# A change to a kernel

A Trainium2 kernel in raw Bass. Each change is traced through the code before it is run; then its result is given, and at the end why.

## The inputs

From the reference program:

~~~python
D_MODEL = 1024
BATCH = 1
SEQ = 512
DEPTH = 1
D_G = D_MODEL // 4
N_GROUPS = 5
D_MIX = N_GROUPS * D_G
N_SUB = 4
HEAD_DIM = D_G // N_SUB
CONV_A = 3
CONV_D = 31
CHUNK = 128
POOL_WINDOWS = (2, 4, 8, 16)
MEM_LEN = 256
LN_EPS = 1e-5
DEEPNORM_ALPHA = (2.0 * DEPTH) ** 0.25
DEEPNORM_BETA = (8.0 * DEPTH) ** -0.25
SPLIT_SIZES = (D_G, D_G, D_G, D_G, D_G, D_G, D_G, D_G, D_G, D_MIX)
D_IN = sum(SPLIT_SIZES)
SPLIT_OFFSETS = tuple(int(o) for o in np.cumsum(SPLIT_SIZES)[:-1])
DEPTH_2 = 2
N_MIXERS = 2
N_MLSTM = (DEPTH_2 + 1) // 2
N_HGRN = DEPTH_2 // 2
CHUNK_2 = 64
M_HEADS = 8
M_DV = D_MODEL // M_HEADS
M_DQK = M_DV // 2
M_QK = M_HEADS * M_DQK
M_V = M_HEADS * M_DV
M_PROJ = 2 * M_QK + 2 * M_V + 2 * M_HEADS
CONV_K = 4
IGATE_CAP = 15.0
HG_EXPAND = 128
HG_HEADS = D_MODEL // HG_EXPAND
HG_DK = HG_EXPAND
HG_DV = D_MODEL // HG_HEADS
HG_PROJ = 2 * HG_HEADS * HG_DK + 2 * D_MODEL
D_FF = 2816
N_EXPERTS = 8
TOP_K = 2
D_FF_EXPERT = D_FF // 2
EPS = 1e-6
NEG = -1e30
def setup_inputs(seed=0):
    out = dict(first_inputs(seed))
    for name, value in second_inputs(seed + 1).items():
        if name != "x":
            out[name + "_2"] = value
    return out
def setup_inputs(seed=0):
    import zlib
    import numpy as np
    out = dict(_drawn_inputs(seed))
    spreads = {}
    factors = {'mem': 3.363,
     'sg_ln_g': 8.0,
     'sg_ln_b': 8.0,
     'sg_b': 4.582,
     'pool_scale': 3.612,
     'cc_dw_b': 8.0,
     'cc_ln_g': 6.406,
     'cc_ln_b': 6.761,
     'w_kv': 3.581,
     'norm1_w_2': 5.624,
     'norm2_w_2': 3.582,
     'final_norm_w_2': 8.894,
     'm_i_bias_2': 8.0,
     'm_conv_b_2': 55.938,
     'm_norm_w_2': 8.0,
     'h_norm_w_2': 8.0}
    for name, (base, spread) in spreads.items():
        noise = np.random.default_rng([zlib.crc32(name.encode()), seed]).standard_normal(out[name].shape)
        drawn = base * np.exp(spread * noise) if base else spread * noise
        out[name] = __import__('jax').numpy.asarray(drawn.astype(out[name].dtype))
    for name, factor in factors.items():
        out[name] = (out[name] * factor).astype(out[name].dtype)
    return out
~~~

## The kernel

This version passes the check below. Parts that the changes do not touch are left out, as marked.

~~~python
from contextlib import ExitStack
import concourse.bass as bass
from concourse import mybir
F32 = mybir.dt.float32
U32 = mybir.dt.uint32
ALU = mybir.AluOpType
ACT = mybir.ActivationFunctionType
AX = mybir.AxisListType.X
P = 128
S = 512
ST = S // P
D = 1024
KD = D // P
DG = 256
MEM = 256
TAPS_A, TAPS_D, TAPS_M = 3, 31, 4
HEADS = 8
FF = 2816
FFE = FF // 2
KF = FF // P
KE = FFE // P
EXPERTS = 8
ALPHA = 2.0 ** 0.25
SLOTS = 8
SLOT = 11 * P
BANKS = 4
BIG = 1e30
# ... lines 28 to 36 stand in the diff
          ("lb", 8), ("h_norm", 8), ("mi_b", 1), ("mf_b", 1)]
CONSTS = [("ident", P), ("tri", P), ("neg", P), ("restart", S), ("pinv", 32), ("pwin", 2), ("eps5", 1),
          ("eps6", 1), ("iota", EXPERTS), ("one", 1), ("before", P), ("first_row", EXPERTS), ("tok_id", ST)]
STREAM = [("kv", 4, KD), ("in", 28, KD), ("out", 8, 10), ("m_in", 24, KD), ("m_out", 8, KD),
          ("ffn_up", 2 * KF, KD), ("ffn_down", 16, KE), ("h_in", 32, KD), ("h_out", 8, KD)]
def columns(table):
    at, out = 0, {}
    for name, n in table:
        out[name] = (at, at + n)
        at += n
    return out, at
PCOL, NPAR = columns(PARAMS)
CCOL, NCST = columns(CONSTS)
class Link:
    def __init__(self, sem):
        self.sem, self.n = sem, 0
    def on(self, eng):
        def step(ins):
            self.n += 1
            ins.then_inc(self.sem, 1)
            eng.wait_ge(self.sem, self.n)
            return ins
        return step
class Stream:
    def __init__(self):
        self.uses, self.last, self.done = [0] * SLOTS, [0] * SLOTS, 0
    def place(self, n, kt, dram):
        plan = Plan()
        plan.n, plan.kt, plan.dram = n, kt, dram
        plan.done = self.done
        plan.uses = list(self.uses)
        plan.free = list(self.last)
        for b in range(n):
            self.uses[b % SLOTS] += 1
            self.last[b % SLOTS] = self.done + b + 1
        self.done += n
# ... lines 73 to 75 left out
def rows(i, n):
    return slice(i * n, (i + 1) * n)
class Chip:
    def __init__(self, nc, ctx):
        self.nc, self.ctx = nc, ctx
        sb = self.sb
        self.X = sb("x_res", [P, KD, S])
        self.HN = sb("x_norm", [P, KD, S])
        self.A = sb("act", [P, 32, S])
        self.W = sb("work", [P, 18, S])
        self.ring = sb("ring", [P, SLOTS, SLOT])
        self.par = sb("par", [P, NPAR])
        self.cst = sb("cst", [P, NCST])
        self.ones128 = sb("ones128", [P, P])
        self.ones256 = sb("ones256", [P, P])
        self.ones1024 = sb("ones1024", [P, P])
        self.ones = sb("ones", [P, P])
        self.lvl = sb("lvl", [P, 8, P], U32)
        self.sel = sb("sel", [HEADS, HEADS, P])
        self.sgw = sb("sgw", [P, 4, P])
        self.sgb = sb("sgb", [P, 2, P])
        self.plw = sb("plw", [P, 2, P])
        self.pw = sb("pw", [P, 2, DG])
        self.gw = sb("gw", [P, KD, 16])
        self.rw = sb("rw", [P, KD, EXPERTS])
# ... lines 101 to 108 stand in the diff
        self.d_rows = dram("normed_rows", (S, D))
        self.d_result = dram("expert_rows", (PASSES * ROWS, D))
        self.ps = ctx.enter_context(nc.psum_tensor("banks", [P, 8, S], F32))
        self.loaded = [self.sem(f"slot{s}_loaded") for s in range(SLOTS)]
        self.blocks_done = self.sem("blocks_done")
        self.evac = self.sem("blocks_out")
        self.vlink, self.alink, self.glink, self.plink = (Link(self.sem(n)) for n in
                                                          ("dve_step", "act_step", "pool_step", "pe_step"))
        self.norm_in, self.norm_mean, self.norm_cent, self.norm_sq, self.norm_var, self.norm_std = (
            self.sem(n) for n in ("norm_in", "norm_mean", "norm_centred", "norm_squared", "norm_var", "norm_std"))
        self.norms = self.means = self.waited = 0
        self.stored = self.sem("stored")
    def sb(self, name, shape, dt=F32):
        return self.ctx.enter_context(self.nc.sbuf_tensor("sb_" + name, shape, dt))
    def sem(self, name):
        return self.ctx.enter_context(self.nc.semaphore(name))
# ... lines 125 to 127 left out
    def c(self, name):
        a, b = CCOL[name]
        return self.cst[:, a:b]
def load_first(m, sp, plan):
    w = plan.kt * P
    for s in range(min(SLOTS, plan.n)):
        if plan.free[s]:
            sp.wait_ge(m.blocks_done, plan.free[s])
        sp.dma_start(m.ring[:, s, 0:w], plan.dram[s]).then_inc(m.loaded[s], 16)
def load_rest(m, sp, plan):
    w = plan.kt * P
    def load(b, s):
        sp.wait_ge(m.blocks_done, b + (plan.done + 1 - SLOTS))
        sp.dma_start(m.ring[:, s, 0:w], plan.dram[b]).then_inc(m.loaded[s], 16)
    turns = plan.n // SLOTS
    if turns > 1:
        with sp.Fori(1, turns) as i:
            for s in range(SLOTS):
                load(i * SLOTS + s, s)
    for b in range(max(turns, 1) * SLOTS, plan.n):
        load(b, b % SLOTS)
def product(m, pe, plan, block, loop=True, after=None):
    def one(b, s, use):
        pe.wait_ge(m.loaded[s], use * 16 + 16 * (plan.uses[s] + 1))
        out = b + (plan.done + 1 - BANKS)
        if not isinstance(out, int) or out > 0:
            pe.wait_ge(m.evac, out)
        block(m.ps[:, s % BANKS, :], m.ring[:, s, :]).then_inc(m.blocks_done, 1)
# ... lines 156 to 179 left out
class Norm:
    def __init__(self, m, v, ones, sq, std, eps, centred, waits=True, bank=4):
# ... lines 182 to 185 left out
        self.v, self.ones, self.sq, self.std, self.eps, self.bank = v, ones, sq, std, eps, bank
        self.n = v.shape[1]
    def pe(self, m, pe):
        bank, nt = m.ps[:, self.bank, :], self.n
# ... lines 190 to 196 left out
        bank = m.ps[:, self.bank + 1, :]
# ... lines 198 to 209 left out
    def root(self, m, act):
        act.wait_ge(m.norm_var, self.k)
        m.nc.scalar.activation(self.std, m.ps[:, self.bank + 1, :], ACT.Sqrt, bias=self.eps).then_inc(m.norm_std, 1)
    def dve(self, m, dve):
        if self.mean_k:
            dve.wait_ge(m.norm_mean, self.mean_k)
            mean = m.ps[:, self.bank, :].unsqueeze(1).broadcast_to([P, self.n, S])
            m.nc.vector.tensor_tensor(self.v, self.v, mean, ALU.subtract).then_inc(m.norm_cent, 1)
        dve.wait_ge(m.norm_std, self.k)
        m.vlink.on(dve)(m.nc.vector.reciprocal(self.std, self.std))
    def spread(self, n=None):
        return self.std.unsqueeze(1).broadcast_to([P, n or self.n, S])
def give(eng, ins, sem, count):
    ins.then_inc(sem, 1)
    eng.wait_ge(sem, count)
DA, DGT, XC, XA, BA, CA, V, U, Q, GATE = 0, 2, 4, 6, 8, 10, 12, 14, 16, 18
YA, YB, YC, YD, YE = 0, 2, 4, 6, 8
def stage_setup(m, a):
    nc = m.nc
    m.s_small, m.s_x, m.s_mem, m.s_gel, m.s_const = (m.sem(n) for n in ("small_loaded", "x_loaded", "mem_loaded",
                                                                        "table_loaded", "consts_set"))
    m.s_zero = m.sem("table_cleared")
    m.memT = m.W[:, 14:18, :].rearrange("p a (b c) -> p (a b) c", c=MEM)
    with nc.Block() as block:
        @block.sync
        def _(sp):
            sp.dma_start(m.memT, a["memT"]).then_inc(m.s_mem, 16)
            load_first(m, sp, m.plans["kv"])
            sp.dma_start(m.X[:], a["xT"]).then_inc(m.s_x, 16)
        @block.scalar
        def _(act):
# ... lines 241 to 248 left out
                              a["sgb"][h].partition_broadcast(64)).then_inc(m.s_small, 16)
            m.n_small = 16 * 16
            act.wait_ge(m.s_small, m.n_small)
            nc.scalar.activation(m.cond[:], m.p("c"), ACT.Silu).then_inc(m.alink.sem, 1)
            m.alink.n += 1
            act.wait_ge(m.alink.sem, m.alink.n)
        @block.vector
        def _(dve):
            step = m.vlink.on(dve)
            for t, v in ((m.ones128, 1 / P), (m.ones256, 1 / DG), (m.ones1024, 1 / D), (m.ones, 1.0)):
                step(nc.vector.memset(t[:], v))
        @block.gpsimd
        def _(pool):
# ... lines 262 to 270 stand in the diff
    sums = [m.HN[:, 2 * i:2 * i + 2, :].rearrange("p a c -> p (a c)") for i in range(2)]
    chunk_in, chunk_used = [m.sem(f"cond_loaded{i}") for i in range(CHUNKS)], m.sem("cond_used")
    acc_ready, acc_done = m.sem("cond_summed"), m.sem("cond_out")
    kv, inn, out = m.plans["kv"], m.plans["in"], m.plans["out"]
    m.kT, m.vm = A[:, 28, :].rearrange("p (j c) -> p j c", c=MEM), A[:, 29, :].rearrange("p (t c) -> p t c", c=DG)
    m.conv = W[:, 10:12, :]
    with nc.Block() as block:
        @block.sync
        def _(sp):
            load_first(m, sp, inn)
            load_rest(m, sp, inn)
            load_first(m, sp, out)
        @block.tensor
        def _(pe):
            pe.wait_ge(m.s_mem, 16)
            keys, values = by_features(m, m.memT, KD), by_tokens(m, m.memT, KD, 2)
            turn = iter((keys, keys, values, values))
            product(m, pe, kv, lambda bank, w: next(turn)(bank, w))
# ... lines 289 to 298 left out
            product(m, pe, inn, by_features(m, m.X, KD), loop=False, after=spread_sums)
        @block.gpsimd
        def _(pool):
            for n in range(2 * 6 * KD * D // COND):
# ... lines 303 to 306 left out
        def _(act):
            step = m.alink.on(act)
            for b in range(4):
                act.wait_ge(m.blocks_done, kv.done + b + 1)
                if b < 2:
                    nc.scalar.activation(m.kT[:, b, :], m.ps[:, b, 0:MEM], ACT.Copy).then_inc(m.evac, 1)
                else:
                    nc.scalar.activation(m.vm[:, :, rows(b - 2, P)],
                                         m.ps[:, b, 0:2 * P].rearrange("p (t c) -> p t c", c=P),
                                         ACT.Copy).then_inc(m.evac, 1)
            for b in range(inn.n):
                act.wait_ge(m.blocks_done, inn.done + b + 1)
                how = (ACT.Sigmoid if DGT <= b < XC else ACT.Gelu_apprx_tanh if V <= b < Q else
                       ACT.Silu if b >= GATE else ACT.Copy)
                nc.scalar.activation(A[:, b, :], m.ps[:, b % BANKS, :], how).then_inc(m.evac, 1)
        @block.vector
        def _(dve):
            step = m.vlink.on(dve)
            ready = lambda tile: dve.wait_ge(m.evac, inn.done + tile)
# ... lines 326 to 388 left out
            for layer in range(2):
                for half, w in ((0, "norm1"), (1, "norm2")):
                    at = layer * 48 + half * 24 + 8
# ... lines 392 to 394 left out
def stage_mix(m):
    nc, A, W, ps = m.nc, m.A, m.W, m.ps
# ... lines 397 to 405 left out
    (vn_ready, vt_ready, vt_out, mixed, mixed_used, conv_ready, conv_act, pw_done, pool_done, score, score_top, probs,
     probs_scaled, pt_ready, pt_out, pv_done, masked, y_out) = (m.sem("mix_" + n) for n in (
# ... lines 408 to 410 left out
    with nc.Block() as block:
# ... lines 412 to 417 left out
        def _(pe):
# ... lines 419 to 443 left out
            for h in range(4):
# ... lines 445 to 455 left out
                        last = nc.tensor.transpose(ps[:, 4 + k, rows(t, P)], prob[:, t, rows(k, P)], m.c("ident"))
                last.then_inc(pt_ready, 1)
                pe.wait_ge(pt_out, h + 1)
                if h == 0:
                    pe.wait_ge(y_out, 1)
# ... lines 461 to 531 left out
    nc, step = m.nc, m.vlink.on(dve)
# ... lines 533 to 536 left out
def stage_out(m):
# ... lines 538 to 540 left out
    with nc.Block() as block:
# ... lines 542 to 550 left out
        def _(dve):
            for b in range(plan.n):
                dve.wait_ge(m.blocks_done, plan.done + b + 1)
                nc.vector.scalar_tensor_tensor(m.X[:, b, :], m.X[:, b, :], ALPHA, m.ps[:, b % BANKS, :], ALU.mult,
                                               ALU.add).then_inc(m.evac, 1)
            dve.wait_ge(m.evac, plan.done + plan.n)
# ... lines 557 to 579 left out
def stage_m_project(m):
    nc, A, W, ps = m.nc, m.A, m.W, m.ps
# ... lines 582 to 585 left out
    gates, gate_in, gate_soft, f_ready, em_in, conv_in, c_ready, cT_ready = (m.sem("m_" + n) for n in (
        "gates", "gate_rows", "gate_funcs", "forget", "floor_in", "conv_in", "decay", "decay_turned"))
    with nc.Block() as block:
# ... lines 589 to 593 left out
        def _(pe):
# ... lines 595 to 600 left out
            turn = iter([parts[0]] * 8 + [parts[1]] * 8 + [parts[0]] * 8)
# ... lines 602 to 608 left out
        def _(act):
# ... lines 610 to 614 left out
            for b in range(plan.n):
                act.wait_ge(m.blocks_done, plan.done + b + 1)
                how = ACT.Sigmoid if b >= 16 else ACT.Copy
                nc.scalar.activation(A[:, b, :], ps[:, b % BANKS, :], how).then_inc(m.evac, 1)
# ... lines 619 to 628 left out
        def _(dve):
# ... lines 630 to 646 left out
            for b in range(8):
                dve.wait_ge(m.evac, plan.done + b + 1)
# ... lines 649 to 660 left out
def stage_m_heads(m):
    nc, A, W, ps, g = m.nc, m.A, m.W, m.ps, m.g
    prob, dens, sq = W[:, 0:4, :], (W[:, 4, :], W[:, 11, :]), W[:, 5:6, :]
    dec = W[:, 6:10, :]
    spread, edge, decay, score, prob_ready, counted, summed = (m.sem("mh_" + n) for n in (
# ... lines 666 to 668 left out
    def totals(pe, h):
# ... lines 670 to 672 left out
        for bank in (6, 5):
# ... lines 674 to 676 left out
            last.then_inc(counted if bank == 6 else summed, 1)
# ... lines 678 to 748 left out
def stage_residual(m, name, act_in, kt, gate, nxt, halves=1):
    nc, plan = m.nc, m.plans[name]
    with nc.Block() as block:
# ... lines 752 to 757 left out
        def _(pe):
            parts = [by_features(m, act_in[:, h * kt:(h + 1) * kt, :], kt) for h in range(halves)]
            turn = iter(parts * plan.n)
            product(m, pe, plan, lambda bank, w: next(turn)(bank, w))
        @block.vector
        def _(dve):
            step = m.vlink.on(dve)
            for b in range(plan.n):
                dve.wait_ge(m.blocks_done, plan.done + b + 1)
                x = m.X[:, b // halves, :]
                nc.vector.scalar_tensor_tensor(x, m.ps[:, b % BANKS, :], gate(b // halves), x, ALU.mult,
                                               ALU.add).then_inc(m.evac, 1)
                if halves > 1:
                    dve.wait_ge(m.evac, plan.done + b + 1)
def stage_ffn(m):
    nc, A, W, ps = m.nc, m.A, m.W, m.ps
    plan = m.plans["ffn_up"]
    silu, = (m.sem("ffn_silu"),)
    pairs = SLOTS // 2
    with nc.Block() as block:
# ... lines 778 to 784 left out
        turns, rest = divmod(plan.n // 2, pairs)
        @block.scalar
        def _(act):
            def one(j, s):
                act.wait_ge(m.blocks_done, j * 2 + (plan.done + 1))
                out = j * 2 + (plan.done - 2)
                act.wait_ge(m.evac, out)
                nc.scalar.activation(W[:, s % 2, :], ps[:, 2 * s % BANKS, :], ACT.Silu).then_inc(silu, 1)
# ... lines 793 to 798 left out
        def _(dve):
            def one(j, s):
                dve.wait_ge(silu, j + 1)
                dve.wait_ge(m.blocks_done, j * 2 + (plan.done + 2))
                out = A[:, bass.ds(j, 1), :] if not isinstance(j, int) else A[:, j:j + 1, :]
                nc.vector.tensor_tensor(out, W[:, s % 2:s % 2 + 1, :], ps[:, (2 * s + 1) % BANKS:(2 * s + 1) % BANKS + 1, :],
                                        ALU.mult).then_inc(m.evac, 2)
# ... lines 806 to 814 left out
def stage_h_project(m):
    nc, A, W, ps = m.nc, m.A, m.W, m.ps
    plan = m.plans["h_in"]
    lb, oml, ex = m.small[:, 16:24], m.small[:, 24:32], m.small[:, 32:40]
    lb_in, lb_exp, both, log_in, log_out = (m.sem("h_" + n) for n in ("lb_in", "lb_exp", "sigmoids", "log_in", "logs"))
    with nc.Block() as block:
# ... lines 821 to 825 left out
        def _(pe):
            parts = by_features(m, m.HN, KD), by_tokens(m, m.HN, KD, ST)
            turn = iter([parts[0]] * 16 + [parts[1]] * 8 + [parts[0]] * 8)
            product(m, pe, plan, lambda bank, w: next(turn)(bank, w), loop=False)
        @block.scalar
        def _(act):
# ... lines 832 to 834 left out
            for b in range(plan.n):
                act.wait_ge(m.blocks_done, plan.done + b + 1)
                bank = ps[:, b % BANKS, :]
                if 8 <= b < 16:
                    nc.scalar.activation(W[:, b - 8, :], bank, ACT.Sigmoid, scale=-1.0).then_inc(both, 1)
                    nc.scalar.activation(A[:, b, :], bank, ACT.Sigmoid).then_inc(m.evac, 1)
                else:
                    nc.scalar.activation(A[:, b, :], bank, ACT.Copy if 16 <= b < 24 else ACT.Silu).then_inc(m.evac, 1)
# ... lines 843 to 848 left out
        def _(dve):
# ... lines 850 to 863 left out
            for h in range(HEADS):
                dve.wait_ge(m.evac, plan.done + 8 + h + 1)
# ... lines 866 to 875 left out
def stage_h_heads(m):
    nc, A, W, ps, H = m.nc, m.A, m.W, m.ps, m.HN
    t_ready, e_ready, q_ready, k_ready, level_done, level_out, edge_in, cross_in, cross_done, cross_out, \
        head_done = (m.sem("hh_" + n) for n in (
# ... lines 880 to 883 left out
    eq, ek, q1, k1, k0 = W[:, 14, :], W[:, 15, :], W[:, 16, :], W[:, 17, :], W[:, 8, 0:P]
# ... lines 885 to 903 left out
    with nc.Block() as block:
# ... lines 905 to 991 left out
        def _(dve):
# ... lines 993 to 1001 left out
            def finish(h, half):
                half = rows(half, S // 2)
# ... lines 1004 to 1012 left out
            for h in range(HEADS):
# ... lines 1014 to 1019 left out
                for j in range(1, LEVELS):
# ... lines 1021 to 1025 left out
                    if j == 4:
                        dve.wait_ge(edge_in, h + 1)
                        step(nc.vector.tensor_tensor(q1[:, P:], q[:, P:], eq[:, P:], ALU.mult))
                        step(nc.vector.tensor_tensor(k1[:, 0:3 * P], k[:, 0:3 * P], ek[:, 0:3 * P], ALU.mult))
                        step(nc.vector.tensor_scalar(ek[:, rows(3, P)], q1[:, rows(3, P)], eq[:, 3 * P - 1:3 * P],
                                                     None, ALU.mult))
                        give(dve, nc.vector.tensor_scalar(k0, k1[:, 0:P], eq[:, 2 * P - 1:2 * P], None, ALU.mult),
                             cross_in, h + 1)
                    if h and j == VALUES + 2:
                        take_values(h - 1)
            take(HEADS - 1, LEVELS - 1)
            for half in range(2):
                finish(HEADS - 2, half)
            take_values(HEADS - 1)
            for half in range(2):
                finish(HEADS - 1, half)
def stage_route(m):
    nc, A, W, ps = m.nc, m.A, m.W, m.ps
    tok = lambda i: W[:, i, 0:ST * EXPERTS].rearrange("p (t e) -> p t e", e=EXPERTS)
    col = lambda i: m.small[:, rows(i, ST)]
# ... lines 1046 to 1053 stand in the diff
        m.sem("r_" + n) for n in ("logits", "exp_in", "exp", "chosen", "ranks", "tables", "scattered", "row_turned",
                                  "row_out", "row_stored"))
    with nc.Block() as block:
        @block.tensor
        def _(pe):
            for t in range(ST):
                for k in range(KD):
                    last = nc.tensor.matmul(ps[:, 4, rows(t, EXPERTS)], m.HN[:, k, rows(t, P)], m.rw[:, k, :],
                                            start=(k == 0), stop=(k == KD - 1))
            last.then_inc(scored, 1)
            for t in range(ST):
                if t >= 2:
                    pe.wait_ge(row_out, t - 1)
                for k in range(KD):
                    last = nc.tensor.transpose(ps[:, 2 * (t % 2) + k // 4, rows(k % 4, P)], m.HN[:, k, rows(t, P)],
                                               m.c("ident"))
                last.then_inc(row_ready, 1)
            pe.wait_ge(chosen, 1)
            for t in range(ST):
                for s in range(t + 1):
                    nc.tensor.matmul(ps[:, 5, rows(t, EXPERTS)], m.c("before") if s == t else m.ones[:],
# ... lines 1075 to 1080 left out
        def _(act):
            for t in range(ST):
                act.wait_ge(row_ready, t + 1)
                give(act, nc.scalar.activation(turned[:, t, :].rearrange("p (a c) -> p a c", c=S),
                                               ps[:, 2 * (t % 2):2 * (t % 2) + 2, :], ACT.Copy), row_out, t + 1)
                act.dma_start(m.d_rows[rows(t, P), :], turned[:, t, :]).then_inc(row_stored, 16)
# ... lines 1087 to 1090 left out
        def _(pool):
            pool.wait_ge(tables, 1)
            for j in range(2):
                for t in range(ST):
                    nc.gpsimd.indirect_dma_start(
                        m.d_tokens, bass.IndirectOffsetOnAxis(ap=m.table[:, j * ST + t:j * ST + t + 1], axis=0),
                        m.table[:, 2 * ST + t:2 * ST + t + 1], None).then_inc(scattered, 16)
            pool.wait_ge(scattered, 16 * 2 * ST)
        @block.vector
        def _(dve):
# ... lines 1101 to 1103 left out
            def best(l, top, one):
                step(nc.vector.tensor_reduce(top, l, AX, ALU.max))
                step(nc.vector.tensor_tensor(eq, l, wide(top), ALU.is_equal))
                step(nc.vector.tensor_tensor(eq, eq, over("iota"), ALU.mult))
                step(nc.vector.tensor_reduce(at, eq, AX, ALU.min))
                step(nc.vector.tensor_tensor(one, over("iota"), wide(at), ALU.is_equal))
            best(logits, top1, one1)
            step(nc.vector.scalar_tensor_tensor(l2, one1, -BIG, logits, ALU.mult, ALU.add))
            best(l2, top2, one2)
            give(dve, nc.vector.tensor_tensor(both, one1, one2, ALU.add), chosen, 1)
            give(dve, nc.vector.tensor_tensor(w2, top2, top1, ALU.subtract), exp_in, 1)
            dve.wait_ge(exp_out, 1)
            step(nc.vector.tensor_scalar(w1, w2, 1.0, None, ALU.add))
            step(nc.vector.reciprocal(w1, w1))
# ... lines 1118 to 1133 stand in the diff
    nc, A, W, ps = m.nc, m.A, m.W, m.ps
    up, down = 2 * KE, KD
    total = up + down
    done = m.stream.done
# ... lines 1138 to 1196 stand in the diff
            passes(sp, body)
# ... lines 1198 to 1283 stand in the diff
    gate2 = gate_of(m, 1, 1)
    row = lambda i: A[:, 2 * i:2 * i + 2, :].rearrange("p a c -> p (a c)")
    gathered, mixed, turned = [m.sem(f"c_gathered{t}") for t in range(ST)], m.sem("c_mixed"), m.sem("c_turned")
    with nc.Block() as block:
        @block.gpsimd
        def _(pool):
            def gather(table):
                for t in range(ST):
                    for j in range(2):
                        nc.gpsimd.indirect_dma_start(
# ... lines 1294 to 1304 stand in the diff
            step = m.vlink.on(dve)
            for t in range(ST):
                dve.wait_ge(gathered[t], 32)
                a1, a2 = row(2 * t), row(2 * t + 1)
                step(nc.vector.tensor_scalar(a1, a1, m.w12[:, t:t + 1], None, ALU.mult))
                give(dve, nc.vector.scalar_tensor_tensor(a1, a2, m.w12[:, ST + t:ST + t + 1], a1, ALU.mult, ALU.add),
                     mixed, t + 1)
            dve.wait_ge(turned, 1)
            for k in range(KD):
                step(nc.vector.scalar_tensor_tensor(m.X[:, k, :], ps[:, k, :], gate2(k), m.X[:, k, :], ALU.mult,
                                                    ALU.add))
        @block.tensor
        def _(pe):
            for t in range(ST):
                pe.wait_ge(mixed, t + 1)
                for k in range(KD):
                    last = nc.tensor.transpose(ps[:, k, rows(t, P)], row(2 * t)[:, rows(k, P)], m.c("ident"))
            last.then_inc(turned, 1)
def stage_final(m, a):
    nc = m.nc
    norm = Norm(m, m.X[:], m.ones1024[:], m.W[:, 0:8, :], m.W[:, 8, :], m.c("eps6"), False, waits=False)
    ready = m.sem("out_ready")
    with nc.Block() as block:
# ... lines 1328 to 1334 left out
        def _(dve):
            norm.dve(m, dve)
            for i in range(KD):
                nc.vector.scalar_tensor_tensor(m.HN[:, i, :], m.X[:, i, :], m.p("final", i), norm.std, ALU.mult,
                                               ALU.mult).then_inc(ready, 1)
        @block.sync
        def _(sp):
            for i in range(KD):
                sp.wait_ge(ready, i + 1)
                sp.dma_start(a["out"][:, i, :], m.HN[:, i, :]).then_inc(m.stored, 16)
            sp.wait_ge(m.stored, 16 * KD)
# ... lines 1346 to 1376 left out
def lay_out(np, i):
# ... lines 1378 to 1380 left out
    row = lambda v: np.pad(v.reshape(HEADS, 1), ((0, P - HEADS), (0, 0)))
# ... lines 1382 to 1408 left out
    m_in, up = i["m_w_in_2"][0], 2 * HEADS
    out["gw"] = tiles(m_in[:, -up:])
    order = [12, 13, 14, 15, 10, 11, 0, 1, 2, 3, 4, 5, 8, 9, 6, 7, 16, 17] + list(range(18, 28))
# ... lines 1412 to 1419 left out
    pair = lambda g, u: np.stack([weight_blocks(np, g), weight_blocks(np, u)], 1).reshape(-1, P, D)
# ... lines 1421 to 1426 left out
def kernel(**inputs):
# ... lines 1428 to 1437 left out
    got = r.results[0]["out"]
    return np.ascontiguousarray(got.transpose(2, 1, 0)).reshape(1, S, D)
~~~

## The check

Each version is built for the chip and then run in the instruction-level simulator with its race detector on. The run must end, and the outputs must be finite and agree with the reference within bounds. A version can fail by a data race, a semaphore race, a deadlock, NaN or inf, wrong values, a read of memory that it has not written, or a refusal by the build. The simulator fills memory that was never written with NaN and refuses most reads of bytes that still belong to an earlier tile.

## Change 1, to the kernel above

~~~diff
--- before.py
+++ after.py
@@ -28,9 +28,11 @@
 COND = 1024
 CHUNKS = 4
 CAP = 192
-PASSES = -(-S // CAP)
-TAIL = CAP - P
-ROWS = EXPERTS * CAP
+CAPS = (CAP, 192, 160, 160, 144, 128, 128, 128)
+FIRST = tuple(sum(CAPS[:r]) for r in range(EXPERTS))
+GATHERS = -(-sum(CAPS) // P)
+ROWS = GATHERS * P
+PASSES = max(-(-min(S, 2 * S // max(r + 1, 2)) // CAPS[r]) for r in range(EXPERTS))
 PARAMS = [("conv_a", TAPS_A * 2), ("sg_g", 2), ("sg_b", 2), ("pool_s", 2), ("dw_w", TAPS_D * 2), ("dw_b", 2),
           ("cc_g", 2), ("cc_b", 2), ("ln_g", 8), ("ln_b", 8), ("c", 8), ("ada_b", 96), ("norm1", 16),
           ("norm2", 16), ("final", 8), ("m_conv_w", TAPS_M * 8), ("m_conv_b", 8), ("m_norm", 8),
@@ -101,8 +103,10 @@
         self.mod = sb("mod", [P, 96])
         self.cond = sb("cond", [P, KD])
         self.small = sb("small", [P, 64])
-        self.table = sb("table", [P, 3 * ST + 2 * EXPERTS + 1], U32)
-        self.zero = sb("zero", [EXPERTS, PASSES * CAP], U32)
+        self.table = sb("table", [P, 3 * ST + GATHERS + 1 + EXPERTS], U32)
+        self.rank_caps = sb("rank_caps", [P, EXPERTS])
+        self.rank_first = sb("rank_first", [P, EXPERTS])
+        self.zero = sb("zero", [EXPERTS, PASSES * ROWS // EXPERTS], U32)
         self.w12 = sb("w12", [P, 2 * ST])
         dram = lambda n, shape, dt=F32: nc.dram_tensor(n, shape, dt, kind="Internal").ap()
         self.d_tokens = dram("tokens_of_expert", (PASSES * ROWS, 1), U32)
@@ -262,9 +266,17 @@
             step = m.glink.on(pool)
             for lo, j in ((0, 64), (64, 0)):
                 step(nc.gpsimd.memset(m.plw[lo:lo + 64, :, j:j + 64], 0.0))
+            for r in range(EXPERTS):
+                step(nc.gpsimd.memset(m.rank_caps[:, r:r + 1], float(CAPS[r])))
+                step(nc.gpsimd.memset(m.rank_first[:, r:r + 1], float(FIRST[r])))
             step(nc.gpsimd.memset(m.zero[:], 0))
             pool.dma_start(m.d_tokens.rearrange("(e r) o -> e (r o)", e=EXPERTS), m.zero[:]).then_inc(m.s_zero, 16)
-            pool.wait_ge(m.s_zero, 16)
+            blank = m.W[0:ROWS - sum(CAPS), 0:2, :]
+            step(nc.gpsimd.memset(blank, 0.0))
+            for p in range(PASSES):
+                pool.dma_start(m.d_result[p * ROWS + sum(CAPS):(p + 1) * ROWS, :],
+                               blank.rearrange("p a c -> p (a c)")).then_inc(m.s_zero, 16)
+            pool.wait_ge(m.s_zero, 16 * (1 + PASSES))
 def stage_project(m):
     nc, A, W = m.nc, m.A, m.W
     chunk = [W[:, 2 + 2 * i:4 + 2 * i, :].rearrange("p a c -> p (a c)") for i in range(CHUNKS)]
@@ -1046,8 +1058,15 @@
     wide = lambda c: c.unsqueeze(2).broadcast_to([P, ST, EXPERTS])
     over = lambda n: m.c(n).unsqueeze(1).broadcast_to([P, ST, EXPERTS])
     logits, l2, eq, one1, one2, both, place = (tok(i) for i in range(7))
+    pair = lambda i: W[:, i, 64:64 + EXPERTS * EXPERTS].rearrange("p (e r) -> p e r", r=EXPERTS)
+    greater, is_rank, picked = (pair(i) for i in range(3))
+    key, rank, cap, first, limit, spare = (W[:, 3, 64 + 8 * i:72 + 8 * i] for i in range(6))
+    of_row = lambda t: t.unsqueeze(2).broadcast_to([P, EXPERTS, EXPERTS])
+    of_col = lambda t: t.unsqueeze(1).broadcast_to([P, EXPERTS, EXPERTS])
+    tokens_wide = lambda t: t.unsqueeze(1).broadcast_to([P, ST, EXPERTS])
     top1, top2, at, slot1, slot2 = (col(i) for i in range(5))
     most = m.small[:, 20:21]
+    over_at = 3 * ST + GATHERS
     w1, w2 = m.w12[:, 0:ST], m.w12[:, ST:2 * ST]
     turned = W[:, 8:16, :].rearrange("p (t a) c -> p t (a c)", t=ST)
     scored, exp_in, exp_out, chosen, placed, tables, scattered, row_ready, row_out, row_stored = (
@@ -1118,16 +1137,34 @@
             step(nc.vector.tensor_tensor(w2, w2, w1, ALU.mult))
             dve.wait_ge(placed, 1)
             ranks = ps[:, 5, 0:(ST + 1) * EXPERTS].rearrange("p (t e) -> p t e", e=EXPERTS)
-            step(nc.vector.tensor_tensor(place, ranks[:, 0:ST, :], over("first_row"), ALU.add))
+            counts = ranks[:, ST, :]
+            step(nc.vector.scalar_tensor_tensor(key, counts, float(EXPERTS), m.c("iota"), ALU.mult, ALU.subtract))
+            step(nc.vector.tensor_tensor(greater, of_col(key), of_row(key), ALU.is_gt))
+            step(nc.vector.tensor_reduce(rank, greater, AX, ALU.add))
+            step(nc.vector.tensor_scalar(rank, rank, float(-EXPERTS), None, ALU.add))
+            step(nc.vector.tensor_tensor(is_rank, of_row(rank), of_col(m.c("iota")), ALU.is_equal))
+            step(nc.vector.tensor_tensor(picked, is_rank, of_col(m.rank_caps[:]), ALU.mult))
+            step(nc.vector.tensor_reduce(cap, picked, AX, ALU.add))
+            step(nc.vector.tensor_tensor(picked, is_rank, of_col(m.rank_first[:]), ALU.mult))
+            step(nc.vector.tensor_reduce(first, picked, AX, ALU.add))
+            step(nc.vector.tensor_tensor(place, ranks[:, 0:ST, :], tokens_wide(first), ALU.add))
+            step(nc.vector.tensor_scalar(spare, cap, -1.0, float(ROWS), ALU.mult, ALU.add))
             for n in range(1, PASSES):
-                step(nc.vector.tensor_scalar(eq, ranks[:, 0:ST, :], float(n * CAP), float(ROWS - CAP), ALU.is_ge,
-                                             ALU.mult))
+                step(nc.vector.tensor_scalar(limit, cap, float(n), None, ALU.mult))
+                step(nc.vector.tensor_tensor(eq, ranks[:, 0:ST, :], tokens_wide(limit), ALU.is_ge))
+                step(nc.vector.tensor_tensor(eq, eq, tokens_wide(spare), ALU.mult))
                 step(nc.vector.tensor_tensor(place, place, eq, ALU.add))
             for one, slot in ((one1, slot1), (one2, slot2)):
                 step(nc.vector.tensor_tensor(one, one, place, ALU.mult))
                 step(nc.vector.tensor_reduce(slot, one, AX, ALU.add))
-            step(nc.vector.tensor_reduce(most, ranks[:, ST, :], AX, ALU.max))
-            step(nc.vector.tensor_copy(m.table[:, 3 * ST + 2 * EXPERTS:], most))
+            step(nc.vector.tensor_tensor(cap, counts, cap, ALU.subtract))
+            step(nc.vector.tensor_reduce(most, cap, AX, ALU.max))
+            step(nc.vector.tensor_scalar(most, most, 0.0, None, ALU.max))
+            step(nc.vector.tensor_copy(m.table[:, over_at:over_at + 1], most))
+            step(nc.vector.tensor_tensor(picked, is_rank, of_row(m.c("iota")), ALU.mult))
+            step(nc.vector.tensor_reduce(key, picked.rearrange("p e r -> p r e"), AX, ALU.add))
+            step(nc.vector.tensor_scalar(key, key, float(EXPERTS), None, ALU.add))
+            step(nc.vector.tensor_copy(m.table[:, over_at + 1:over_at + 1 + EXPERTS], key))
             step(nc.vector.tensor_copy(m.table[:, 2 * ST:3 * ST], m.c("tok_id")))
             give(dve, nc.vector.tensor_copy(m.table[:, 0:2 * ST], m.small[:, 3 * ST:5 * ST]), tables, 1)
 def stage_experts(m, a):
@@ -1138,59 +1175,66 @@
     used = [len(range(s, total, SLOTS)) for s in range(SLOTS)]
     uses = list(m.stream.uses)
     per_pass = EXPERTS * total
-    rows_of = lambda i: m.table[:, 3 * ST + i * EXPERTS:3 * ST + (i + 1) * EXPERTS]
-    most = m.table[0:1, 3 * ST + 2 * EXPERTS:3 * ST + 2 * EXPERTS + 1]
-    tokens = m.d_tokens.rearrange("(p e r) o -> p r (e o)", e=EXPERTS, r=CAP)
+    over_at = 3 * ST + GATHERS
+    over = m.table[0:1, over_at:over_at + 1]
+    token_rows = m.table[:, 3 * ST:3 * ST + GATHERS]
+    tokens = m.d_tokens.rearrange("(p t q) o -> p q (t o)", t=GATHERS, q=P)
     order = m.sem("e_order")
-    BUFS = 4
-    got = [(W[:, 4 * i:4 * i + 2, :].rearrange("p a c -> p (a c)"),
-            W[0:TAIL, 4 * i + 2:4 * i + 4, :].rearrange("p a c -> p (a c)")) for i in range(BUFS)]
-    three = lambda t: t.rearrange("p a c -> p (a c)").rearrange("p (k c) -> p k c", c=CAP)
+    BUFS = 8
+    got = [W[:, 2 * i:2 * i + 2, :].rearrange("p a c -> p (a c)") for i in range(BUFS)]
+    got_used = [len(range(i, GATHERS, BUFS)) for i in range(BUFS)]
     flat = A[:].rearrange("p a c -> p (a c)")
-    hid = flat[:, 24 * S:24 * S + KE * CAP].rearrange("p (k c) -> p k c", c=CAP)
-    yT = three(A[:, 29:32, :])
+    xT = flat[:, 0:KD * ROWS].rearrange("p (k c) -> p k c", c=ROWS)
+    hid = flat[:, KD * ROWS:KD * ROWS + KE * CAP].rearrange("p (k c) -> p k c", c=CAP)
+    yT = flat[:, KD * ROWS + KE * CAP:KD * ROWS + (KE + KD) * CAP].rearrange("p (k c) -> p k c", c=CAP)
     silu_t = [W[:, 16 + i, 0:CAP] for i in range(2)]
-    out_rows = [m.HN[:, 0:2, :], m.HN[0:TAIL, 2:4, :]]
-    idx_in, got_in, turned, turned_out, silu, hidden, y_out, y_turned, y_rows, y_stored, gathers = (
-        m.sem("e_" + n) for n in ("rows_in", "gathered", "turned", "turned_out", "silu", "hidden", "y", "y_turned",
-                                  "y_rows", "y_stored", "pass_done"))
+    out_rows = [(m.HN[:, 4 * i:4 * i + 2, :], m.HN[:, 4 * i + 2:4 * i + 4, :]) for i in range(2)]
+    need = [-(-(FIRST[r] + CAPS[r]) // P) for r in range(EXPERTS)]
+    stores = [0]
+    for r in range(EXPERTS):
+        stores.append(stores[-1] + (2 if CAPS[r] > P else 1))
+    idx_in, turned, turned_out, silu, y_turned, y_copied = (
+        m.sem("e_" + n) for n in ("rows_in", "turned", "turned_out", "silu", "y_turned", "y_copied"))
+    y_stored = [m.sem(f"e_y_stored{i}") for i in range(2)]
+    stored = [sum(16 * (stores[q + 1] - stores[q]) for q in range(i, EXPERTS, 2)) for i in range(2)]
     got_sem = [m.sem(f"e_gathered{i}") for i in range(BUFS)]
     def passes(eng, body):
         body(0)
-        n = eng.value_load(most, min_val=0, max_val=S)
-        with eng.If(n > CAP):
+        n = eng.value_load(over, min_val=0, max_val=S)
+        with eng.If(n > 0):
             with eng.Fori(1, PASSES) as p:
                 body(p)
+    def first_pass(p):
+        return isinstance(p, int)
     with nc.Block() as block:
         @block.gpsimd
         def _(pool):
             def body(p):
-                if not isinstance(p, int):
-                    pool.wait_ge(y_stored, p * (32 * EXPERTS) + 16)
-                pool.dma_start(rows_of(0), tokens[p, 0:P, :],
-                               allow_slow_non_contiguous=True).then_inc(idx_in, 16)
-                pool.dma_start(rows_of(1)[0:TAIL, :], tokens[p, P:CAP, :],
-                               allow_slow_non_contiguous=True).then_inc(idx_in, 16)
-                pool.wait_ge(idx_in, p * 32 + 32)
+                if not first_pass(p):
+                    for i in range(2):
+                        pool.wait_ge(y_stored[i], p * stored[i])
+                    pool.sem_inc(order, 1)
+                pool.dma_start(token_rows, tokens[p], allow_slow_non_contiguous=True).then_inc(idx_in, 16)
+                pool.wait_ge(idx_in, p * 16 + 16)
                 pool.sem_inc(order, 1)
-                for e in range(EXPERTS):
-                    if e >= BUFS:
-                        pool.wait_ge(turned, p * EXPERTS + (e - BUFS + 1))
+                for i in range(GATHERS):
+                    if i >= BUFS:
+                        pool.wait_ge(turned, p * GATHERS + (i - BUFS + 1))
                         pool.sem_inc(order, 1)
-                    for i, n in ((0, P), (1, TAIL)):
-                        nc.gpsimd.indirect_dma_start(
-                            got[e % BUFS][i], None, m.d_rows,
-                            bass.IndirectOffsetOnAxis(ap=rows_of(i)[0:n, e:e + 1], axis=0)
-                        ).then_inc(got_sem[e % BUFS], 16)
+                    nc.gpsimd.indirect_dma_start(
+                        got[i % BUFS], None, m.d_rows,
+                        bass.IndirectOffsetOnAxis(ap=token_rows[:, i:i + 1], axis=0)
+                    ).then_inc(got_sem[i % BUFS], 16)
             passes(pool, body)
         @block.sync
         def _(sp):
             def body(p):
-                with sp.Fori(0, EXPERTS) as e:
+                with sp.Fori(0, EXPERTS) as r:
+                    e = sp.value_load(m.table[0:1, bass.ds(r + (over_at + 1), 1)], min_val=0, max_val=EXPERTS - 1)
                     for b in range(total):
                         s = b % SLOTS
                         prev = b - SLOTS if b >= SLOTS else (used[s] - 1) * SLOTS + s - total
-                        sp.wait_ge(m.blocks_done, p * per_pass + e * total + (done + prev + 1))
+                        sp.wait_ge(m.blocks_done, p * per_pass + r * total + (done + prev + 1))
                         src = a["w_moe_up"][e * up + b] if b < up else a["w_moe_down"][e * down + (b - up)]
                         w = D if b < up else FFE
                         sp.dma_start(m.ring[:, s, 0:w], src).then_inc(m.loaded[s], 16)
@@ -1198,86 +1242,114 @@
         @block.tensor
         def _(pe):
             def body(p):
-                for e in range(EXPERTS):
-                    pe.wait_ge(got_sem[e % BUFS], p * (32 * (EXPERTS // BUFS)) + 32 * (e // BUFS + 1))
-                    if not isinstance(p, int) or e:
-                        pe.wait_ge(turned_out, p * EXPERTS + e)
+                def turn(i):
+                    pe.wait_ge(got_sem[i % BUFS], p * (16 * got_used[i % BUFS]) + 16 * (i // BUFS + 1))
+                    if not first_pass(p) or i >= 2:
+                        pe.wait_ge(turned_out, p * GATHERS + (i - 1))
                     for k in range(KD):
-                        bank, col = 4 + k // 2, (k % 2) * CAP
-                        nc.tensor.transpose(ps[:, bank, col:col + P], got[e % BUFS][0][:, rows(k, P)], m.c("ident"))
-                        last = nc.tensor.transpose(ps[:, bank, col + P:col + CAP], got[e % BUFS][1][:, rows(k, P)],
-                                                   m.c("ident")[0:TAIL, 0:TAIL])
+                        last = nc.tensor.transpose(ps[:, 4 + 2 * (i % 2) + k // 4, rows(k % 4, P)],
+                                                   got[i % BUFS][:, rows(k, P)], m.c("ident"))
                     last.then_inc(turned, 1)
-                pe.wait_ge(turned_out, p * EXPERTS + EXPERTS)
-                pe.sem_inc(order, 1)
-                with pe.Fori(0, EXPERTS) as e:
+                def turn_result(r):
+                    pe.wait_ge(m.evac, p * per_pass + (r * total + done + total))
+                    pe.wait_ge(turned_out, p * GATHERS + need[min(r + 1, EXPERTS - 1)])
+                    for k in range(KD):
+                        last = nc.tensor.transpose(ps[:, 4 + k // 4, rows(k % 4, P)], yT[:, k, 0:P], m.c("ident"))
+                    tail = CAPS[r] - P
+                    for k in range(KD if tail else 0):
+                        last = nc.tensor.transpose(ps[0:tail, 6 + k // 4, rows(k % 4, P)], yT[:, k, P:CAPS[r]],
+                                                   m.c("ident"))
+                    last.then_inc(y_turned, 1)
+                if not first_pass(p):
+                    pe.wait_ge(y_copied, p * stores[EXPERTS])
+                    pe.sem_inc(order, 1)
+                for i in range(need[0]):
+                    turn(i)
+                for r in range(EXPERTS):
+                    base, cap = r * total + done, CAPS[r]
+                    pe.wait_ge(turned_out, p * GATHERS + need[r])
+                    pe.sem_inc(order, 1)
                     for b in range(total):
                         s = b % SLOTS
-                        pe.wait_ge(m.loaded[s], p * (16 * used[s] * EXPERTS) + e * (16 * used[s]) +
-                                   16 * (uses[s] + b // SLOTS + 1))
+                        if b == 4 and r:
+                            turn_result(r - 1)
+                        if b == up:
+                            if r and r < EXPERTS - 1:
+                                pe.wait_ge(y_copied, p * stores[EXPERTS] + stores[r])
+                                pe.sem_inc(order, 1)
+                            for i in range(need[r], need[min(r + 1, EXPERTS - 1)]):
+                                turn(i)
+                            pe.wait_ge(m.evac, p * per_pass + (base + up))
+                            pe.sem_inc(order, 1)
+                        pe.wait_ge(m.loaded[s], p * (16 * used[s] * EXPERTS) + 16 * (uses[s] + r * used[s] + b // SLOTS + 1))
                         prev = b - BANKS if b >= BANKS else max(range(b, total, BANKS)) - total
-                        pe.wait_ge(m.evac, p * per_pass + e * total + (done + prev + 1))
+                        pe.wait_ge(m.evac, p * per_pass + (base + prev + 1))
                         kt = KD if b < up else KE
-                        if b == up:
-                            pe.wait_ge(hidden, p * (KE * EXPERTS) + e * KE + KE)
                         for k in range(kt):
-                            act = flat[:, bass.ds(e * (3 * S) + k * CAP, CAP)] if b < up else hid[:, k, :]
-                            last = nc.tensor.matmul(ps[:, b % BANKS, 0:CAP], m.ring[:, s, rows(k, P)], act,
+                            act = xT[:, k, FIRST[r]:FIRST[r] + cap] if b < up else hid[:, k, 0:cap]
+                            last = nc.tensor.matmul(ps[:, b % BANKS, 0:cap], m.ring[:, s, rows(k, P)], act,
                                                     start=(k == 0), stop=(k == kt - 1))
                         last.then_inc(m.blocks_done, 1)
-                    pe.wait_ge(m.evac, p * per_pass + e * total + (done + total))
-                    pe.wait_ge(turned_out, p * EXPERTS + EXPERTS)
-                    pe.wait_ge(y_rows, p * EXPERTS + e + 1)
-                    for k in range(KD):
-                        nc.tensor.transpose(ps[:, 4 + k // 4, rows(k % 4, P)], yT[:, k, 0:P], m.c("ident"))
-                        last = nc.tensor.transpose(ps[0:TAIL, 6 + k // 4, rows(k % 4, P)], yT[:, k, P:CAP],
-                                                   m.c("ident"))
-                    last.then_inc(y_turned, 1)
+                turn_result(EXPERTS - 1)
             passes(pe, body)
         @block.scalar
         def _(act):
             def body(p):
-                for e in range(EXPERTS):
-                    act.wait_ge(turned, p * EXPERTS + (e + 1))
-                    give(act, nc.scalar.activation(
-                        flat[:, 3 * S * e:3 * S * (e + 1)].rearrange("p (b c) -> p b c", c=2 * CAP),
-                        ps[:, 4:8, 0:2 * CAP], ACT.Copy), turned_out, p * EXPERTS + (e + 1))
-                with act.Fori(0, EXPERTS) as e:
-                    base = p * per_pass + e * total
+                def take_turned(i):
+                    act.wait_ge(turned, p * GATHERS + (i + 1))
+                    pair = 4 + 2 * (i % 2)
+                    nc.scalar.activation(xT[:, :, rows(i, P)],
+                                         ps[:, pair:pair + 2, :].rearrange("p a (b c) -> p (a b) c", c=P),
+                                         ACT.Copy).then_inc(turned_out, 1)
+                def take_result(r):
+                    n, tail = stores[r], CAPS[r] - P
+                    act.wait_ge(y_turned, p * EXPERTS + (r + 1))
+                    if not first_pass(p) or r >= 2:
+                        before = sum(16 * (stores[q + 1] - stores[q]) for q in range(r % 2, r, 2))
+                        act.wait_ge(y_stored[r % 2], p * stored[r % 2] + before)
+                    main, rest = out_rows[r % 2]
+                    nc.scalar.activation(main, ps[:, 4:6, :], ACT.Copy).then_inc(y_copied, 1)
+                    if tail:
+                        nc.scalar.activation(rest[0:tail], ps[0:tail, 6:8, :], ACT.Copy).then_inc(y_copied, 1)
+                    act.wait_ge(y_copied, p * stores[EXPERTS] + stores[r + 1])
+                    row = p * ROWS + FIRST[r]
+                    act.dma_start(m.d_result[bass.ds(row, P), :],
+                                  main.rearrange("p a c -> p (a c)")).then_inc(y_stored[r % 2], 16)
+                    if tail:
+                        act.dma_start(m.d_result[bass.ds(row + P, tail), :],
+                                      rest[0:tail].rearrange("p a c -> p (a c)")).then_inc(y_stored[r % 2], 16)
+                for i in range(need[0]):
+                    take_turned(i)
+                for r in range(EXPERTS):
+                    base, cap = r * total + done, CAPS[r]
                     for j in range(KE):
-                        act.wait_ge(m.blocks_done, base + (done + 2 * j + 1))
-                        act.wait_ge(m.evac, base + (done + 2 * (j - 1) if j > 1 else done + 2 * (j - 1 + KE) - total))
-                        nc.scalar.activation(silu_t[j % 2], ps[:, 2 * j % BANKS, 0:CAP], ACT.Silu).then_inc(silu, 1)
+                        if j == 2 and r:
+                            take_result(r - 1)
+                        act.wait_ge(m.blocks_done, p * per_pass + (base + 2 * j + 1))
+                        act.wait_ge(m.evac, p * per_pass + (base + max(2 * (j - 1), 0)))
+                        nc.scalar.activation(silu_t[j % 2][:, 0:cap], ps[:, 2 * j % BANKS, 0:cap],
+                                             ACT.Silu).then_inc(silu, 1)
+                    for i in range(need[r], need[min(r + 1, EXPERTS - 1)]):
+                        take_turned(i)
                     for d in range(down):
                         b = up + d
-                        act.wait_ge(m.blocks_done, base + (done + b + 1))
-                        nc.scalar.activation(yT[:, d, :], ps[:, b % BANKS, 0:CAP], ACT.Copy).then_inc(m.evac, 1)
-                    act.wait_ge(y_turned, p * EXPERTS + e + 1)
-                    act.wait_ge(y_stored, p * (32 * EXPERTS) + e * 32 + 16)
-                    nc.scalar.activation(out_rows[0], ps[:, 4:6, :], ACT.Copy).then_inc(y_out, 1)
-                    nc.scalar.activation(out_rows[1], ps[0:TAIL, 6:8, :], ACT.Copy).then_inc(y_rows, 1)
-                    act.wait_ge(y_out, p * EXPERTS + e + 1)
-                    act.wait_ge(y_rows, p * EXPERTS + e + 2)
-                    row = p * (EXPERTS * CAP) + e * CAP
-                    for i, n, at in ((0, P, 0), (1, TAIL, P)):
-                        act.dma_start(m.d_result[bass.ds(row + at, n), :],
-                                      out_rows[i].rearrange("p a c -> p (a c)")).then_inc(y_stored, 16)
-                act.wait_ge(y_stored, p * (32 * EXPERTS) + (32 * EXPERTS + 16))
-            act.sem_inc(y_rows, 1)
-            act.sem_inc(y_stored, 16)
+                        act.wait_ge(m.blocks_done, p * per_pass + (base + b + 1))
+                        nc.scalar.activation(yT[:, d, 0:cap], ps[:, b % BANKS, 0:cap], ACT.Copy).then_inc(m.evac, 1)
+                take_result(EXPERTS - 1)
+                for i in range(2):
+                    act.wait_ge(y_stored[i], p * stored[i] + stored[i])
+                act.sem_inc(order, 1)
             passes(act, body)
         @block.vector
         def _(dve):
             def body(p):
-                with dve.Fori(0, EXPERTS) as e:
-                    base = p * per_pass + e * total
+                for r in range(EXPERTS):
+                    base, cap = r * total + done, CAPS[r]
                     for j in range(KE):
-                        dve.wait_ge(silu, p * (KE * EXPERTS) + e * KE + (j + 1))
-                        dve.wait_ge(m.blocks_done, base + (done + 2 * j + 2))
-                        nc.vector.tensor_tensor(hid[:, j, :], silu_t[j % 2], ps[:, (2 * j + 1) % BANKS, 0:CAP],
-                                                ALU.mult).then_inc(m.evac, 2)
-                        dve.wait_ge(m.evac, base + (done + 2 * j + 2))
-                        dve.sem_inc(hidden, 1)
+                        dve.wait_ge(silu, p * (KE * EXPERTS) + (r * KE + j + 1))
+                        dve.wait_ge(m.blocks_done, p * per_pass + (base + 2 * j + 2))
+                        nc.vector.tensor_tensor(hid[:, j, 0:cap], silu_t[j % 2][:, 0:cap],
+                                                ps[:, (2 * j + 1) % BANKS, 0:cap], ALU.mult).then_inc(m.evac, 2)
             passes(dve, body)
 def stage_combine(m):
     nc, A, W, ps = m.nc, m.A, m.W, m.ps
@@ -1294,11 +1366,11 @@
                             row(2 * t + j), None, table,
                             bass.IndirectOffsetOnAxis(ap=m.table[:, j * ST + t:j * ST + t + 1], axis=0)
                         ).then_inc(gathered[t], 16)
-            most = m.table[0:1, 3 * ST + 2 * EXPERTS:3 * ST + 2 * EXPERTS + 1]
-            n = pool.value_load(most, min_val=0, max_val=S)
-            with pool.If(n > CAP):
+            over = m.table[0:1, 3 * ST + GATHERS:3 * ST + GATHERS + 1]
+            n = pool.value_load(over, min_val=0, max_val=S)
+            with pool.If(n > 0):
                 gather(m.d_result)
-            with pool.If(n <= CAP):
+            with pool.If(n <= 0):
                 gather(m.d_result[0:ROWS, :])
         @block.vector
         def _(dve):
~~~

### Trace

Step 1. Hunks in order.
- Constants: `CAPS`, `FIRST`, `GATHERS`, `ROWS`, `PASSES` replace a uniform cap; `TAIL` is gone.
- Chip: `table` is resized, `rank_caps` and `rank_first` are new, `zero` is resized.
- Setup: Pool fills the new tables and zeroes the unused end of `d_result` from W[0:48, 0:2].
- Route: experts are ranked by count, giving cap, first row, overflow and expert order; W rows 0-3 from column 64, table columns.
- Experts: ten 128-row gathers, work unrolled by rank, PSUM banks 4-7 shared by input and result transposes, new semaphores `y_copied` and `y_stored[2]`; `hidden`, `y_rows`, `y_out` are gone.
- Combine: the overflow test becomes `n > 0`.

Step 2. Constants. The caps sum to 1232, GATHERS=10, ROWS=1280. FIRST=(0,192,384,544,704,848,976,1104). The r-th largest count is at most 512,512,341,256,204,170,146,128, so PASSES=3. need=(2,3,5,6,7,8,9,10). stores=(0,2,4,6,8,10,11,12,13). stored=(112,96). got_used=(2,2,1,1,1,1,1,1).

Step 3. SBUF. `zero` falls from 576 to 480 words, `table` grows by 2, and 16 words are new; the net is a fall. In A, xT takes 10240, hid 2112, yT 1536: 13888 of 16384 words. Table columns run 12+10+1+8=31, and `over_at+1+EXPERTS` is 31. All fit.

Step 4. Setup. `d_tokens` has 3840 words and `zero` is [8, 480], so the shapes agree. `blank` is [48,1024], matching rows 1232 to 1279 of each pass. `step(nc.gpsimd.memset(blank, 0.0))` waits on the Pool link before the DMA. memT sits in W[14:18], apart from W[0:2]. `pool.wait_ge(m.s_zero, 16 * (1 + PASSES))` asks for 64, the full total of four DMAs, so no partial count passes. The lines 241 to 248 are left out; the printed part loads small tables.

Step 5. Is the ranking right? `best` multiplies by iota and takes the min, so iota is negative; lay_out's line is left out, and e-8 fits both old and new use. key = 8*count - iota, distinct per expert and exact in fp32. `greater[e,r]` is key[r] > key[e], whose sum over r is the number of larger keys, 0 to 7. Adding -8 matches iota[r]. `picked` then sums to CAPS[rank] and FIRST[rank]. Each tensor_tensor has at most one PSUM input (`ranks` or `counts`), the other in SBUF; the Trainium skill's PSUM page forbids two tensor inputs from PSUM, and none occurs. Counts must be equal on all partitions; the matmul for column ST is in lines 1075 to 1080, left out, though `m.ones` gives every partition the total.

Step 6. Place. Rank k in pass n should go to n*ROWS + first + k - n*cap. The loop adds ROWS-cap for each n with k >= n*cap, giving first + k + n*(ROWS-cap): the same. `key` is reused for expert order: the sum over e of is_rank*iota[e], plus 8, is e of rank r. `cap` is overwritten by counts-cap after its last use. Scratch at W[:,0:3,64:128] and W[:,3,64:112] misses tok's columns 0:32 and `turned` in W[8:16]. Each op is stepped, so no same-engine stale read.

Step 7. Gathers. `tokens[p]` is [128,10] with entry (q,t) = slot t*128+q; `xT[:, :, rows(i, P)]` keeps that slot order. For i=8 Pool waits turned>=1 and for i=9 >=2, so got[0] and got[1] are free, and their first DMA has landed, since PE waited for 16. The second wait is 32. In pass 1, Pool waits y_stored 112 and 96, which follow all earlier transposes. Unfilled slots hold token 0, cleared in setup.

Step 8. PE banks 4-7. turn(i) uses 4,5 or 6,7 by parity and waits turned_out >= i-1, so turn i-2 is out. Does a turn overwrite a result not yet copied? At b==22 of r=1..6, `pe.wait_ge(y_copied, p * stores[EXPERTS] + stores[r])` covers result r-1. At r=0 there is no result in pass 0, and pass p starts with y_copied >= 13p. At r=7 there are no turns. And turn_result(7) after result 6 has no y_copied wait: it waits evac for all of r=7, whose last eight increments are ACT copies issued after `act.wait_ge(y_copied, ...)` in take_result(6). That closes it. turn_result(r-1) over an uncopied turn: it waits turned_out >= need[r].

Step 9. Deadlock, r=1. PE issues blocks 0-3; ACT needs only blocks 0 and 2 for j=0,1, then waits y_turned. PE at b==4 waits evac base, already reached by ACT's yT copies, and turned_out>=3, given in r=0. y_turned fires; ACT copies and issues stores; j=2 needs evac base+2, from DVE j=0, and block 4, whose own wait is base+1. At b==22, turn(3) wants turned_out>=2 and turn(4) >=3, both present. ACT then takes both before its d loop. For r=7, need lists are empty and take_result(7) follows turn_result(7). No cycle.

Step 10. Could evac be met by wrong increments? For each r DVE adds 22, then ACT 8. ACT's first yT copy needs block 22, issued only after evac base+22. DVE's first product of r+1 needs silu from ACT, after the eight copies in ACT's strict FIFO. The order is fixed. silu_t[j%2] at j=2 waits base+2, so DVE j=0 has read; at j=0,1 it waits base, covering j=9 and 10 before. Removing `hidden` is covered by the PE wait at b==up, since evac is incremented by the DVE write itself.

Step 11. Reuse of hid, yT, xT. DVE writes hid for r+1 after blocks_done base+2, past all down products of r. ACT writes yT after block 23 of r+1, past turn_result(r) at b==4. take_turned during r writes columns from need[r]*128, beyond r's last column. hid, yT and PSUM reads use 0:cap only, as written. Banks 0-3: b=0 waits base-1, covering block 28 in bank 0; b=2 and 3 wait base-3 and base-2 for blocks 26 and 27.

Step 12. Stores. For r=2 ACT waits y_stored[0]>=32, the full total of r=0's two DMAs; pass 1 r=0 waits 112. Tails are 64,64,32,32,16, partitions from 0. d_result rows cover 0 to 1231, and 1232 up are zeroed, so the combine gather over 0:ROWS sees only written rows. Over n>0 all three passes run.

Step 13. SP. `e = sp.value_load(m.table[0:1, bass.ds(r + (over_at + 1), 1)]...)` reads columns 23-30, written by DVE in the earlier block; Pool's DMA writes columns 12-21. Loaded counts, uses + r*used + b//8 + 1, match issue order. A register-addressed value_load is the one construct the printed code had not used; the Trainium skill does not say anything on it.

Step 14. Weighing. No fault was found. The riskiest access is turn_result(7) writing banks 4 and 5 over result 6, closed by the evac wait behind ACT's `y_copied` wait. Remaining doubt lies in iota's unseen value and the dynamic value_load. The forecast is that it passes.

Verdict before the run: it passes the check (chance of passing: 80 in 100).

### Result

The version passed the check. It also gave the right result on a Trainium2 chip.

## Why change 1 passed

A near version failed with a semaphore race:

~~~text
SemaphoreRace: Activation (I-15149) waits for semaphore $201 e_y_stored >= 32, which can be met by Activation (I-15035) (incremented it to 16), Activation (I-15036) (incremented it to 32) and also by Activation (I-15094) (incremented it to 48), Activation (I-15095) (incremented it to 64): on hardware the wait may pass after either.
~~~

From that version to this one (the hunks that bear on the fault; 3 others are left out):

~~~diff
--- before.py
+++ after.py
@@ -1189,6 +1194,8 @@
     for r in range(EXPERTS):
         stores.append(stores[-1] + (2 if CAPS[r] > P else 1))
-    idx_in, turned, turned_out, silu, y_turned, y_copied, y_stored = (
-        m.sem("e_" + n) for n in ("rows_in", "turned", "turned_out", "silu", "y_turned", "y_copied", "y_stored"))
+    idx_in, turned, turned_out, silu, y_turned, y_copied = (
+        m.sem("e_" + n) for n in ("rows_in", "turned", "turned_out", "silu", "y_turned", "y_copied"))
+    y_stored = [m.sem(f"e_y_stored{i}") for i in range(2)]
+    stored = [sum(16 * (stores[q + 1] - stores[q]) for q in range(i, EXPERTS, 2)) for i in range(2)]
     got_sem = [m.sem(f"e_gathered{i}") for i in range(BUFS)]
     def passes(eng, body):
@@ -1298,6 +1306,6 @@
                     act.wait_ge(y_turned, p * EXPERTS + (r + 1))
                     if not first_pass(p) or r >= 2:
-                        freed = stores[r - 1] if r else stores[EXPERTS - 1] - stores[EXPERTS]
-                        act.wait_ge(y_stored, p * (16 * stores[EXPERTS]) + 16 * freed)
+                        before = sum(16 * (stores[q + 1] - stores[q]) for q in range(r % 2, r, 2))
+                        act.wait_ge(y_stored[r % 2], p * stored[r % 2] + before)
                     main, rest = out_rows[r % 2]
                     nc.scalar.activation(main, ps[:, 4:6, :], ACT.Copy).then_inc(y_copied, 1)
@@ -1307,8 +1315,8 @@
                     row = p * ROWS + FIRST[r]
                     act.dma_start(m.d_result[bass.ds(row, P), :],
-                                  main.rearrange("p a c -> p (a c)")).then_inc(y_stored, 16)
+                                  main.rearrange("p a c -> p (a c)")).then_inc(y_stored[r % 2], 16)
                     if tail:
                         act.dma_start(m.d_result[bass.ds(row + P, tail), :],
-                                      rest[0:tail].rearrange("p a c -> p (a c)")).then_inc(y_stored, 16)
+                                      rest[0:tail].rearrange("p a c -> p (a c)")).then_inc(y_stored[r % 2], 16)
                 for i in range(need[0]):
                     take_turned(i)
~~~

`out_rows` has two buffers, and result r reuses the one of r-2, so ACT must know that r-2's stores have landed. `act.wait_ge(y_stored[r % 2], p * stored[r % 2] + before)` does this with one semaphore per buffer.

For r=2 in pass 0 the wait is for 32 on `y_stored[0]`. Result 0's two DMAs give exactly 32, result 1's go to `y_stored[1]`, and result 2's are issued only after the wait.

The near version counted every store on one `y_stored`. Its `freed` for r=2 is `stores[1]`=2, hence the message's wait for 32. I-15035 and I-15036 (to 16 and 32) are likely result 0's stores, and I-15094 and I-15095 (to 48 and 64) result 1's. Both pairs could be in flight at that wait.

The rule stands in the message and on the Trainium skill's DMA page: completion is not FIFO per issuing engine, and two DMAs in flight that share a semaphore can fill each other's count, so an in-flight slot needs its own when its wait does not count the others' increments and nothing orders them after it or after the increments it counts. On a chip ACT could overwrite rows that result 0's store was still reading (the near version on a chip: not run).

The trace in hindsight. The forecast was right. Step 12 decided it: it found 32 to be the full total of result 0's two DMAs. It left unsaid that result 1's stores increment the other semaphore, which is what the near version lacked, and step 14 ranked another access as riskiest.

Step 13 is false in "the one construct the printed code had not used": the reduce over `picked.rearrange("p e r -> p r e")` is also a form that the earlier printed code lacks. Step 11 is off by one in "after block 23 of r+1": ACT's first yT copy waits for `blocks_done` base+23, which is block 22 counted from 0, as step 10 has it; its conclusion stands, since block 22 also follows the transposes at b==4. The totals 112 and 96 recount correctly.

Step 5 inferred iota's values (e-8) and took the count column from left-out lines. The pass settles both for the tested inputs, and shows that the dynamic `value_load` builds and works.

To carry over. Where DMA stores from rotating buffers may be in flight together, check that each buffer's reuse wait counts on a semaphore that no other in-flight buffer's stores increment, unless the wait counts those increments too or they are ordered after it or after the increments it counts, and that its value is the full total.
